# A change to a kernel

A Trainium2 kernel in raw Bass. Each change is traced through the code before it is run; then its result is given, and at the end why.

## The inputs

From the reference program:

~~~python
D_MODEL = 1024
BATCH = 1
SEQ = 512
DEPTH = 2
HEAD_DIM = 64
HGRN_WIDTH = D_MODEL // 4
HGRN_HEADS = HGRN_WIDTH // HEAD_DIM
HGRN_CHUNK = 64
FOURIER_WIDTH = D_MODEL // 4
FOURIER_GROUPS = FOURIER_WIDTH // HEAD_DIM
ATTN_WIDTH = D_MODEL // 2
ATTN_HEADS = ATTN_WIDTH // HEAD_DIM
MIX_WIDTH = HGRN_WIDTH + FOURIER_WIDTH + ATTN_WIDTH
DILATED_PATTERNS = ((128, 1), (512, 4), (2048, 16))
ROPE_THETA = 10000.0
D_FF = 4 * D_MODEL
RMS_EPS = 1e-6
NEG_BIG = -1e30
IN_SPLITS = (HGRN_WIDTH, HGRN_WIDTH, HGRN_WIDTH, HGRN_WIDTH, HGRN_WIDTH, FOURIER_WIDTH, ATTN_WIDTH, ATTN_WIDTH, ATTN_WIDTH)
IN_WIDTH = sum(IN_SPLITS)
SPLIT_POINTS = [sum(IN_SPLITS[:i + 1]) for i in range(len(IN_SPLITS) - 1)]
DEPTH_2 = 1
RW_HEADS = 8
RW_HEAD_DIM = 64
RW_DIM = RW_HEADS * RW_HEAD_DIM
W_LORA = 64
A_LORA = 64
G_LORA = 128
GN_EPS = 64e-5
MLA_HEADS = 8
QK_NOPE = 64
QK_ROPE = 32
V_HEAD = 64
Q_LORA = 384
KV_LORA = 256
Q_BLOCK = 128
N_GROUPS = 4
EXPERTS_PER_GROUP = 8
TOP_K = 2
def setup_inputs(seed=0):
    out = dict(first_inputs(seed))
    for name, value in second_inputs(seed + 1).items():
        if name != "x":
            out[name + "_2"] = value
    return out
def setup_inputs(seed=0):
    import zlib
    import numpy as np
    out = dict(_drawn_inputs(seed))
    spreads = {}
    factors = {'rw_w_up_2': 18.456,
     'rw_a0_2': 2.843,
     'rw_gn_w_2': 21.872,
     'rw_gn_b_2': 25.311,
     'mla_g_qa_2': 8.0,
     'mla_g_kva_2': 5.657,
     'moe_b_group_2': 19.603,
     'moe_b_router_2': 28.003,
     'final_norm_g_2': 7.765,
     'rw_k_k_2': 3.56,
     'rw_k_a_2': 4.042,
     'ffn_norm_g_2': 6.005}
    for name, (base, spread) in spreads.items():
        noise = np.random.default_rng([zlib.crc32(name.encode()), seed]).standard_normal(out[name].shape)
        drawn = base * np.exp(spread * noise) if base else spread * noise
        out[name] = __import__('jax').numpy.asarray(drawn.astype(out[name].dtype))
    for name, factor in factors.items():
        out[name] = (out[name] * factor).astype(out[name].dtype)
    return out
~~~

## The kernel

This version passes the check below. Parts that the changes do not touch are left out, as marked.

~~~python
from contextlib import ExitStack
import numpy as np
import concourse.bass as bass
from concourse import mybir
F32 = mybir.dt.float32
F32R = mybir.dt.float32r
I32 = mybir.dt.int32
U8 = mybir.dt.uint8
U32 = mybir.dt.uint32
ALU = mybir.AluOpType
ACT = mybir.ActivationFunctionType
AX_X = mybir.AxisListType.X
ADD, SUB, MUL, MAX, MIN = ALU.add, ALU.subtract, ALU.mult, ALU.max, ALU.min
S = 512
D = 1024
SLOT = 2048
UNIT = 1024
NRAW = 2
NUNIT = 3
# ... lines 20 to 51 left out
    def at(self, name, *key):
        return (self.handle(name), 0) if self.counting else (self.handles[name], self.values[name, key])
    def did(self, name, *key, by=1):
        n = self.count[name] = self.count.get(name, 0) + by
        if self.counting:
            assert (name, key) not in self.values, (name, key)
            self.values[name, key] = n
        assert self.values[name, key] == n, (name, key)
        return self.handle(name), by
    def sent(self, name, *key):
        return self.did(name, *key, by=16)
    def last(self, name):
        return self.handle(name), self.count.get(name, 0)
    def mark(self, name, *key):
        self.values[name, key] = self.count[name]
# ... lines 67 to 76 left out
class Eng:
    def __init__(self, raw):
        self.raw, self.seen = raw, {}
    def wait_ge(self, sem, value):
        if value > self.seen.get(sem.name, 0):
            self.seen[sem.name] = value
            self.raw.wait_ge(sem, value)
# ... lines 84 to 86 left out
        return self.raw.matmul(o, i, ident, is_transpose=True, start=True, stop=True)
    def act(self, o, i, f, scale=1.0, bias=None, accum=None):
        if bias is None and accum is None:
            return self.raw.activation(o, i, f, scale=scale)
        if accum is None:
            return self.raw.activation(o, i, f, scale=scale, bias=bias)
        return self.raw.activation(o, i, f, scale=scale, bias=bias, accum_out=accum)
    def tt(self, o, a, b, op):
        return self.raw.tensor_tensor(o, a, b, op)
    def ts(self, o, a, s1, s2, op0, op1=None):
# ... lines 97 to 99 left out
    def stt(self, o, a, s, b, op0, op1):
        return self.raw.scalar_tensor_tensor(o, a, s, b, op0, op1)
    def cp(self, o, a):
        return self.raw.tensor_copy(o, a)
    def recip(self, o, a):
        return self.raw.reciprocal(o, a)
# ... lines 106 to 113 left out
    def fill(self, o, x):
        return self.raw.memset(o, x)
# ... lines 116 to 125 left out
        self.A, self.lo, self.hi = A, lo, hi
    def take(self, n):
        assert self.lo + n <= self.hi, (self.lo, n, self.hi)
        self.lo += n
        return self.A[:, self.lo - n:self.lo]
    def last(self, n):
        self.hi -= n
        assert self.lo <= self.hi
        return self.A[:, self.hi:self.hi + n]
def bcast(ap, axis, n):
    a = ap.unsqueeze(axis)
    shape = list(a.shape)
    shape[axis] = n
    return a.broadcast_to(shape)
def t3(ap, n):
    return ap.rearrange("p (a b) -> p a b", a=n)
# ... lines 142 to 148 left out
    def __init__(self, n, chunks, kind, to=None, j=0, ly=0):
        self.n, self.chunks, self.kind, self.to, self.j, self.ly = n, chunks, kind, to, j, ly
def build(nc, I, out):
    ctx = ExitStack()
    with ctx:
        P = Book(nc, ctx)
        at, did, sent, last, mark = P.at, P.did, P.sent, P.last, P.mark
# ... lines 156 to 160 left out
        small, RSb = sb(ctx, "small", 384), sb(ctx, "RS", S)
        RS = RSb[:, :]
# ... lines 163 to 172 left out
        hdram = nc.dram_tensor("h_rows", (S, D), F32).ap()
        kept = nc.dram_tensor("kept", (20, 128, S), F32).ap()
        ydram = nc.dram_tensor("y_rows", (2 * S, D), F32).ap()
# ... lines 176 to 179 left out
        A_mix = [phase(f"mix{i}", NA)[0] for i in range(2)]
# ... lines 181 to 189 left out
        with ExitStack() as st:
            R_moe = sb(st, "R_moe", (4 + 2 * NSPLIT) * D, F32R)
# ... lines 192 to 196 left out
        def v(name, i=0, n=1):
            o, w = VO[name]
            return V[:, o + i:o + i + n]
        def bk(i):
# ... lines 201 to 207 stand in the diff
        lm, le0, le1, ls = (small[:, 112 + 4 * i:116 + 4 * i] for i in range(4))
        lbs = [small[:, 128:132], small[:, 132:136]]
        oml = [small[:, 136:140], small[:, 140:144]]
        chunks, units = [], []
        lins = []
        def chunk(src, kind="split"):
# ... lines 214 to 218 left out
        def lin(src, kind, to=None, j=0, ly=0):
# ... lines 220 to 223 left out
        def unit(u):
            cs = slice(u % NUNIT * UNIT, (u % NUNIT + 1) * UNIT)
            return WH[:, cs], WL[:, cs]
        class Mix:
            pass
        def mix_memory(ly):
# ... lines 230 to 236 left out
            m.aq2, m.k3, m.L3, m.ag2 = t3(m.aq, 2), t3(m.k2, 4), t3(m.L, 4), t3(m.ag, 2)
            m.ai3, m.u3, m.cq3, m.ck3, m.cv3 = t3(m.ai, 4), t3(m.u, 4), t3(cq, 4), t3(ck, 4), t3(cv, 4)
            m.sg = [m.scratch[:, 0:S], m.scratch[:, S:2 * S]]
            m.B = ar.take(4 * 516)
            m.B3 = m.B.rearrange("p (g j) -> p g j", j=129)
            m.E, m.K, m.Q = m.L[:, 0:2 * S], (m.L[:, 2 * S:4 * S], ar.take(2 * S)), (ar.take(S), ar.take(S))
            m.E8 = m.E.rearrange("p (g t) -> p g t", t=128)
            m.q8 = m.aq.rearrange("p (g t) -> p g t", t=128)
            m.Kt, m.Sc = ar.take(2 * S), ar.take(4 * S)
            m.St, m.dec = ar.take(4 * 2 * 64), small[:, 160:168]
# ... lines 247 to 273 left out
            f.hh, f.hl = t3(R_ffn[ly][:, 0:16 * S], 16), t3(R_ffn[ly][:, 16 * S:32 * S], 16)
# ... lines 275 to 283 left out
        s2 = Mix()
        mo = Mix()
        s2.sum = S_op[1][:, 2 * S:3 * S]
        s2.sq = [S_op[1][:, i * S:(i + 1) * S] for i in (3, 4)]
        ar = Arena(A_sec, 0, NA)
        s2.Z = t3(ar.take(12 * S), 12)
        s2.zr, s2.zk, s2.zv = s2.Z[:, 0:4], s2.Z[:, 4:8], s2.Z[:, 8:12]
        s2.sgd, s2.zwa = ar.take(S), ar.take(S)
        s2.yrw = t3(ar.take(4 * S), 4)
        s2.wa, s2.gu = ar.last(S), ar.last(S)
        shared = ar.lo
        s2.qn = s2.ymla = s2.yrw
        s2.cb = [ar.take(S + 1) for _ in range(2)]
        s2.df = [ar.take(S) for _ in range(2)]
        s2.qd, s2.kvd, s2.kr = t3(ar.take(3 * S), 3), t3(ar.take(2 * S), 2), ar.take(S)
        s2.lat = [s2.qd[:, i, :] for i in range(3)] + [s2.kvd[:, 0, :], s2.kvd[:, 1, :], s2.kr]
        s2.qr, s2.kn, s2.vt = t3(ar.take(2 * S), 2), t3(ar.take(4 * S), 4), t3(ar.take(4 * S), 4)
        s2.scratch, s2.rs1, s2.rt = ar.take(2 * S), ar.take(S), ar.take(S)
        s2.Sb = [s2.scratch[:, 0:S], s2.scratch[:, S:2 * S], s2.rs1, s2.rt]
        s2.PT = [s2.qd[:, i, :] for i in range(3)] + [s2.kvd[:, 0, :]]
        s2.ms, s2.rs, s2.ris = (small[:, 256 + 32 * i:288 + 32 * i] for i in range(3))
        s2.tab = [ar.take(S) for _ in range(4)]
        s2.Sb += s2.tab[1:3]
        s2.r1 = ar.take(S)
        ar.lo = shared
        s2.keep = [ar.last(S) for _ in range(2)]
        s2.aa, s2.kkv = t3(ar.take(4 * S), 4), t3(ar.take(4 * S), 4)
        chunks_at = ar.lo
        NB65 = 4 * 8 * 65
        Bw, E1, E2 = ar.take(NB65), ar.take(NB65), ar.take(NB65)
        s2.Bw, s2.E1, s2.E2 = Bw, E1, E2
        s2.B3, s2.E13, s2.E23 = (x.rearrange("p (g j) -> p g j", j=65) for x in (Bw, E1, E2))
        s2.ksq = [E2[:, i * S:(i + 1) * S] for i in range(4)]
        s2.rmask, s2.rn = ar.take(8 * 65), ar.take(S)
        s2.midc, s2.e_in, s2.e_out, s2.e_oi = (small[:, 256 + 32 * i:288 + 32 * i] for i in range(4))
        ar.lo = chunks_at
        s2.tok = [ar.take(S) for _ in range(3)]
        s2.G = {n: ar.take(S) for n in ("AT", "X", "XT", "T1", "ak", "rb", "rk")}
        s2.rhs, s2.sa = s2.zwa[:, 0:256], s2.zwa[:, 256:512]
        s2.S0, s2.id64 = [s2.wa[:, 0:256], s2.wa[:, 256:512]], ar.take(64)
        s2.bonus, s2.gg = t3(ar.take(4 * S), 4), t3(ar.take(4 * S), 4)
        s2.gsq = [s2.G[n] for n in ("AT", "X", "T1", "ak")]
        s2.grn = s2.G["rb"]
        s2.gate, s2.ym = t3(GB[:, :], 16), t3(YM[:, :], 4)
        s2.sq2 = A_sec[:, 8 * S:10 * S]
        s2.tb = [A_sec[:, (18 + i) * S:(19 + i) * S] for i in range(4)]
        W2 = I["w_in2"]
        s2.low = [lin([W2[7 + j, 0]], "lat", [s2.lat[2 * j], s2.lat[2 * j + 1]], j) for j in range(3)]
        s2.shift = [lin([W2[j, 0]], "shift", j=j) for j in (6, 2)]
        s2.qn_c, s2.qr_c, s2.kv_c = chunk(I["qn_up"], "raw"), chunk(I["qr_up"], "raw"), chunk(I["kv_up"], "raw")
        s2.shift += [lin([W2[j, 0]], "shift", j=j) for j in (3, 0, 1, 4, 5)]
        s2.gates = [lin([W2[10 + t, 0]], "keep", 2 * t, j) for j, t in enumerate((4, 5, 6, 7, 0, 1, 2, 3))]
        s2.wm_c, s2.wr2_c = ([chunk(I["wb"][b, j], "raw") for j in range(2)] for b in (1, 0))
        s2.out = [lin([I["w_out2"][j, 0]], "res", (s2.sq2, 5), j) for j in range(4)]
        s2.wr_c = chunk(I["wr"], "raw")
# ... lines 339 to 353 left out
        def sp_first(e):
            for h in range(2):
                cs = slice(h * UNIT, (h + 1) * UNIT)
                e.dma(slot(0)[:, cs], chunks[0][0][:, cs]).then_inc(*(sent("raw0", 0) if h else sent("first")))
                for i in range(4 * h, 4 * h + 4):
                    e.dma(Xt[:, i, :], I["x"][i]).then_inc(*sent(f"in{i}"))
        def act_hi(e, u):
            if u < len(units):
                n, h = units[u]
                e.wait_ge(*(at(f"raw{n % NRAW}", n) if u else at("first")))
# ... lines 364 to 366 left out
        def dve_lo(e, u):
            if u < len(units):
# ... lines 369 to 371 left out
                e.tt(lo, slot(n)[:, h * UNIT:(h + 1) * UNIT], hi.bitcast(F32), SUB).then_inc(*did("w_lo", u))
# ... lines 373 to 405 left out
        def pe_lin(e, l):
            for ci, n in enumerate(l.chunks):
                u0 = chunks[n][2]
                for h in range(2):
# ... lines 410 to 413 left out
                    for m in range(2):
                        if ci + h == 0:
                            clear(e, l, m)
                        for k in range(4):
# ... lines 418 to 420 left out
                            cs = slice(k * 256 + m * 128, k * 256 + (m + 1) * 128)
                            first = ci + h + k == 0
# ... lines 423 to 506 left out
        def dve_made(e, l):
            norm = 2 * l.ly if l.kind == "hid" else 3 if l.kind in ("lat", "shift", "keep") else 2 * l.ly - 1
            for m in range(2):
# ... lines 510 to 526 left out
                elif l.kind == "hid":
# ... lines 528 to 530 left out
                    e.tt(f.rl[m], ps, RS, MUL).then_inc(*did("lin_dve", "ps", l.n, m))
                elif l.kind == "shift":
# ... lines 533 to 535 left out
                    e.tt(s2.cb[m][:, 1:S + 1], ps, RS, MUL).then_inc(*did("lin_dve", "ps", l.n, m))
                elif l.kind == "lat":
                    e.tt(l.to[m], ps, RS, MUL).then_inc(*did("lin_dve", "ps", l.n, m))
                elif l.kind == "keep":
                    if l.j:
                        e.wait_ge(*at(f"kept{m}", l.j - 1))
                    e.tt(s2.keep[m], ps, RS, MUL).then_inc(*did("lin_dve", "ps", l.n, m))
            for m in range(2):
# ... lines 544 to 554 left out
                elif l.kind == "hid":
                    f, half = l.to
                    e.wait_ge(*at("lin_dve", "ps", l.n, m))
                    e.stt(f.rl[m], f.rl[m], 0.0, f.rl[m], MAX, MUL).then_inc(*did("ffn_dve", l.ly, half, "sq", 2 * l.j + m))
                elif l.kind == "shift":
# ... lines 560 to 562 left out
                    e.tt(s2.df[m], cb[:, 0:S], cb[:, 1:S + 1], SUB).then_inc(*did("lin_dve", "df", l.n, m))
                    e.wait_ge(*at("lin_dve", "df", l.n, m))
                    e.stt(dst, s2.df[m], v("mu", i), cb[:, 1:S + 1], MUL, ADD).then_inc(*did("lin_dve", "z", l.n, m))
                elif l.kind == "res" and l.to[1] is not None:
                    dve_next(e, l.to[1], 2 * l.j + m)
            if l.kind == "hid":
                f, half = l.to
                for m in range(2):
                    t = 2 * l.j + m
                    e.wait_ge(*at("ffn_act", l.ly, half, "hi", t))
                    e.tt(f.hl[:, t, :], f.rl[m], f.hh[:, t, :].bitcast(F32), SUB).then_inc(
                        *did("ffn_dve", l.ly, half, "lo", t))
        def dve_next(e, n, i):
            hi, lo, w = following(n, i)
            if lo is not None:
                e.wait_ge(*at("nrm_act", n, "hi", i))
                e.stt(lo, Xt[:, i, :], w, hi.bitcast(F32), MUL, SUB).then_inc(*did("nrm_dve", n, "lo", i))
        def pool_made(e, l):
            if l.kind == "res" and l.to[1] is not None:
                sq, n = l.to
                for m in range(2):
                    i = 2 * l.j + m
                    if 0 < i < (7 if n == 5 else 6):
                        e.wait_ge(*at("nrm_act", n, "sq", i))
                        if i > 1:
                            e.wait_ge(*at("nrm_pool", n, "add", i - 1))
                        e.tt(RS, RS, sq[:, m * S:(m + 1) * S], ADD).then_inc(*did("nrm_pool", n, "add", i))
                    if n == 3 and i:
                        e.wait_ge(*at("nrm_act", "mix", "sq", i))
                        if i > 1:
                            e.wait_ge(*at("nrm_pool", "mix", "add", i - 1))
                        e.tt(s2.sum, s2.sum, s2.sq[m], ADD).then_inc(*did("nrm_pool", "mix", "add", i))
# ... lines 595 to 622 left out
        def pe_sum8(e, n, tmp):
            for i in range(8):
                e.wait_ge(*at("nrm_act", n, "sq", i))
                e.mm(bk(7), c("ones"), tmp[:, i % 2 * S:(i % 2 + 1) * S], i == 0, i == 7).then_inc(
                    *did("nrm_pe", n, "sum", i))
        def act_square8(e, n, tmp):
            for i in range(8):
                if i >= 2:
                    e.wait_ge(*at("nrm_pe", n, "sum", i - 2))
                e.act(tmp[:, i % 2 * S:(i % 2 + 1) * S], Xt[:, i, :], ACT.Square).then_inc(*did("nrm_act", n, "sq", i))
            e.wait_ge(*at("nrm_pe", n, "sum", 7))
            e.act(RS, bk(7), ACT.Sqrt, 1.0 / D, eps).then_inc(*did("nrm_act", n, "root"))
        def pe_sum(e, n, sq):
            e.wait_ge(*at("nrm_pool", n, "add", 5))
            e.mm(bk(7), c("ones"), RS, True, False)
            e.wait_ge(*at("nrm_act", n, "sq", 6))
            e.mm(bk(7), c("ones"), sq[:, 0:S], False, False)
            e.wait_ge(*at("nrm_act", n, "sq", 7))
            e.mm(bk(7), c("ones"), sq[:, S:2 * S], False, True).then_inc(*did("nrm_pe", n, "sum"))
        def act_root(e, n):
            act_to(e, RS, n)
        def dve_inverse(e, n):
            e.wait_ge(*at("nrm_act", n, "root"))
            e.recip(RS, RS).then_inc(*did("nrm_dve", n, "rs"))
        def dve_column(e, n):
            e.wait_ge(*at("nrm_pe", n, "col"))
            e.cp(rcol, bk(7)[:, 0:4]).then_inc(*did("nrm_dve", n, "col"))
        def pe_column(e, n):
            e.wait_ge(*at("nrm_dve", n, "rs"))
            for k in range(4):
                t = e.mm(bk(7)[:, k:k + 1], RS[0:1, k * 128:(k + 1) * 128], c("ones")[0:1, 0:1])
            t.then_inc(*did("nrm_pe", n, "col"))
        def between(steps, **parts):
            for i, _ in enumerate(steps):
                if i % 2 and f"s{i // 2}" in parts:
# ... lines 658 to 666 stand in the diff
        def pe_twice(e):
            pe_sum(e, 3, mixes[1].ffn.scratch)
# ... lines 669 to 685 stand in the diff
            def __init__(self, banks, name):
                self.banks, self.name, self.n = banks, name, 0
            def next(self):
                self.n += 1
                return self.n - 1, bk(self.banks[(self.n - 1) % len(self.banks)])
# ... lines 691 to 701 left out
        def halves(ap, l, second, lo=0):
# ... lines 703 to 708 left out
        def rec_pe(e, x):
# ... lines 710 to 712 left out
            for dr in range(2):
# ... lines 714 to 773 left out
                for hp in range(2):
                    e.wait_ge(*freed(turn))
                    _, b = turn.next()
                    for ch in range(4):
                        cs, inter = slice(ch * 128, (ch + 1) * 128), ch != order[0]
# ... lines 779 to 794 left out
            t.then_inc(*did("rec_pe", ly, "sum"))
            yield
            e.wait_ge(*at("rec_dve", ly, "ri"))
            for hp in range(2):
                e.wait_ge(*freed(turn))
                _, b = turn.next()
                e.mm(b, c("hexp")[32 * hp:32 * hp + 32, :], x.E[32 * hp:32 * hp + 32, 0:S]).then_inc(
# ... lines 802 to 892 left out
        def rec_dve(e, x):
# ... lines 894 to 903 left out
            for dr in range(2):
                Bd, sh = x.B3[:, dr * 8:dr * 8 + 8, :], 1 - dr
                def apart(l):
                    w = 2 ** l
                    mid = Bd[:, :, w:w + 128 - 2 * w + 1:2 * w] if l < 6 else Bd[:, :, 64:65]
                    mid = bcast(mid, 3, w)
# ... lines 910 to 1146 left out
        def att_dve(e, ly, m, klen, mask, scale, evac, B=ATT):
            for p in range(19):
# ... lines 1149 to 1157 left out
                if 1 <= p < 17:
                    kl = klen((p - 1) % 4)
                    for hh in range(2):
                        e.wait_ge(*at("att_act", ly, "e", p - 1, hh))
                        e.recip(col(m.ris, p - 1, hh), col(m.rs, p - 1, hh)).then_inc(*did("att_dve", ly, "r", p - 1, hh))
# ... lines 1163 to 1188 left out
        def first_square(e, i):
# ... lines 1190 to 1192 left out
            e.act(o, Xt[:, i, :], ACT.Square).then_inc(*did("nrm_act", -1, "sq", i))
# ... lines 1194 to 1208 left out
        def win_dve(e, x):
            def evac(e, hp):
                e.wait_ge(*at("att_act", x.ly, "hi", hp))
                e.tt(HLt[:, 4 + hp, :], bk(7), HHt[:, 4 + hp, :].bitcast(F32), SUB).then_inc(*did("att_dve", x.ly, "lo", hp))
# ... lines 1213 to 1219 left out
            if x.ly == 0:
                steps["s0"], steps["s2"] = first_angles, lambda: next(angles)
                angles = dve_tables(e, 64, x.tab, c("invf64"))
# ... lines 1223 to 1231 left out
        def dve_tables(e, key, tab, invf):
            pi, ang, n, r = tab
            e.wait_ge(*at("pos", key))
            e.cp(ang, pi.bitcast(I32)).then_inc(*did("tab_dve", key, "p"))
# ... lines 1236 to 1242 left out
            for name, q, x in (("sin", 0.0, r), ("cos", 0.25, pi)):
# ... lines 1244 to 1247 left out
                e.ts(n, n, MAGIC, None, SUB).then_inc(*did("tab_dve", key, name, 2))
                e.wait_ge(*last("tab_dve"))
                e.stt(x, n, -c1, ang, MUL, ADD).then_inc(*did("tab_dve", key, name, 3))
                for i, cc in enumerate((c2, c3)):
                    e.wait_ge(*last("tab_dve"))
                    e.stt(x, n, -cc, x, MUL, ADD).then_inc(*did("tab_dve", key, name, 4 + i))
# ... lines 1254 to 1265 left out
        LD = float(-np.exp(-0.5))
        def of_chunk(x, ch):
# ... lines 1268 to 1273 stand in the diff
        def rw_pe(e):
            turn = Turn(RW, "rw")
# ... lines 1276 to 1313 left out
            e.wait_ge(*at("rw_dve", "rn"))
            for j in range(4):
                b = bank()
                e.mm(b, c("hexp")[32 * j:32 * j + 32, :], s2.rn[32 * j:32 * j + 32, :]).then_inc(*did("rw_pe", "kb", j))
# ... lines 1318 to 1322 left out
            e.wait_ge(*at("rw_dve", "first"))
            for m in range(2):
                e.wait_ge(*at("lin_dve", "z", s2.shift[-1].n, m))
            for dc in range(4):
                def scores(name, l, r):
                    both_halves(parts(bank()), feat(l, dc), feat(r, dc)).then_inc(*did("rw_pe", dc, name))
                def tokens(i, src):
                    b = parts(bank())
                    for i2, x in enumerate(feat(src, dc)):
# ... lines 1332 to 1337 stand in the diff
                for l in range(1, 6):
                    e.wait_ge(*at("rw_dve", dc, "X", l - 1))
                    both_halves(parts(bank()), parts(G["AT"]), parts(G["X"])).then_inc(*did("rw_pe", dc, "t", l))
                    if l == 1:
                        e.wait_ge(*at("rw_dve", "scaled"))
                        scores("ak", s2.zk, s2.kkv)
                    elif l == 2:
                        scores("rb", s2.aa, s2.zr)
                    elif l == 3:
                        scores("rk", s2.zk, s2.zr)
                    elif l == 4:
                        tokens(0, s2.aa)
                        tokens(1, s2.zk)
# ... lines 1351 to 1358 left out
                for c2 in range(2):
# ... lines 1360 to 1365 left out
                    summed(parts(bank(), 0, 4), (parts(G["ak"], o, 4), V), (of_one(s2.kkv, ch), parts(S0, 0, 4))).then_inc(
                        *did("rw_pe", "r", ch))
                    b = bank()
                    if c2 == 0:
                        e.wait_ge(*at("rw_dve", "gp", dc))
                        e.mm(b, c("ones64"), s2.bonus[:, dc, :]).then_inc(*did("rw_pe", "gp", dc))
# ... lines 1372 to 1383 left out
                    e.wait_ge(*at("rw_dve", dc, "rk"))
# ... lines 1385 to 1403 left out
        def rw_act(e):
# ... lines 1405 to 1413 left out
            for j in range(4):
                n, b = turn.next()
                e.wait_ge(*at("rw_pe", "w", j))
                e.act(s2.E13[:, j * 8:(j + 1) * 8, 1:65], t3(b, 8), ACT.Sigmoid, 1.0, v("w0", j)).then_inc(*read("rw_act", turn, n))
# ... lines 1418 to 1420 left out
                e.act(s2.aa[:, j, :], b, ACT.Sigmoid, 1.0, v("a0", j)).then_inc(*read("rw_act", turn, n))
# ... lines 1422 to 1424 left out
            for j in range(4):
                e.wait_ge(*at("lin_dve", "z", s2.shift[1 + j // 2].n, j % 2))
                e.act(s2.ksq[j], s2.zk[:, j, :], ACT.Square, v("kk", j)).then_inc(*did("rw_act", "ksq", j))
            n, b = turn.next()
            e.wait_ge(*at("rw_pe", "kn"))
            e.act(s2.rn, b, ACT.Sqrt).then_inc(*read("rw_act", turn, n))
            mark("rw_act", "kn")
            yield
            for _ in range(2):
# ... lines 1434 to 1444 stand in the diff
                    n, b = turn.next()
                    e.wait_ge(*at("rw_pe", dc, "tok", i))
# ... lines 1447 to 1453 left out
                for l in range(1, 6):
# ... lines 1455 to 1458 left out
                    elif dc:
# ... lines 1460 to 1464 left out
                    elif l == 4:
# ... lines 1466 to 1473 left out
                for c2 in range(2):
# ... lines 1475 to 1479 left out
                    e.act(s2.rhs, b[:, 0:256], ACT.Copy).then_inc(*read("rw_act", turn, n))
                    mark("rw_act", "r", ch)
                    n, b = turn.next()
                    if c2:
                        e.wait_ge(*at("rw_pe", "gg", dc))
                        e.act(s2.gg[:, dc, :], b, ACT.Copy).then_inc(*read("rw_act", turn, n))
                    yield
                    n, b = turn.next()
                    e.wait_ge(*at("rw_pe", "sa", ch))
                    if ch:
# ... lines 1490 to 1499 left out
                    e.act(s2.yrw[:, :, ch * 64:(ch + 1) * 64], t3(b[:, 0:256], 4), ACT.Copy).then_inc(*read("rw_act", turn, n))
# ... lines 1501 to 1510 left out
            e.act(s2.grn, b, ACT.Sqrt, 1.0 / 64, gneps).then_inc(*read("rw_act", turn, n))
# ... lines 1512 to 1516 left out
        def rw_pool(e):
            e.wait_ge(*at("nrm_act", 3, "root"))
            for m in range(2):
                e.fill(s2.cb[m][:, 0:1], 0.0).then_inc(*did("sh_pool", "edge", m))
            e.wait_ge(*at("att_dve", "ml", "lo", 3))
            e.fill(s2.rmask, 1.0).then_inc(*did("rw_pool", "ones"))
            e.fill(s2.E13[:, :, 0:1], 0.0)
            e.wait_ge(*at("rw_pool", "ones"))
            e.fill(t3(s2.rmask, 8)[:, :, 0:1], 0.0).then_inc(*did("rw_pool", "edge"))
            e.wait_ge(*at("rw_dve", "scaled"))
            e.fill(s2.S0[0], 0.0).then_inc(*did("rw_pool", "s0"))
            yield
        def rw_dve(e):
            turn = Turn(RW, "rw")
            G = s2.G
            def step(ins, *key):
                ins.then_inc(*did("rw_dve", *key))
                e.wait_ge(*last("rw_dve"))
            def eight(x):
                return t3(x, 8)
            e.wait_ge(*at("rw_pool", "edge"))
            for j in range(4):
# ... lines 1539 to 1541 left out
                cs = slice(j * 520, (j + 1) * 520)
                e.scan(s2.Bw[:, cs], s2.rmask, s2.E1[:, cs]).then_inc(*did("rw_dve", "scan", j))
# ... lines 1544 to 1547 left out
            step(e.ts(s2.rn, s2.rn, 1e-12, None, MAX), "rm")
            e.recip(s2.rn, s2.rn).then_inc(*did("rw_dve", "rn"))
            yield
            for j0 in (0, 2):
                for j in (j0, j0 + 1):
                    n, b = turn.next()
                    e.wait_ge(*at("rw_pe", "kb", j))
                    e.stt(s2.kkv[:, j, :], s2.zk[:, j, :], v("kk", j), b, MUL, MUL).then_inc(*read("rw_dve", turn, n))
                    e.wait_ge(*at("rw_act", "a", j))
                    e.ts(s2.ksq[j], s2.aa[:, j, :], -1.0, v("ka", j), ADD, MUL).then_inc(*did("rw_dve", "f", j))
                for j in (j0, j0 + 1):
                    e.wait_ge(*at("rw_dve", "f", j))
# ... lines 1560 to 1584 stand in the diff
                    e.wait_ge(*at("rw_pe", dc, name))
                    if dc:
                        e.wait_ge(*at("rw_pe", "y", 2 * dc - 1))
                    e.tt(eight(G[name]), eight(b), bcast(c(mask), 1, 8), MUL).then_inc(*read("rw_dve", turn, n))
                    mark("rw_dve", dc, name)
                if dc:
                    e.wait_ge(*at("rw_pe", "sa", 2 * dc - 1))
                else:
                    for m in range(2):
                        e.wait_ge(*at("lin_dve", "z", s2.shift[-1].n, m))
                for name in ("XT", "X"):
                    e.cp(eight(G[name]), bcast(s2.id64, 1, 8)).then_inc(*did("rw_dve", dc, "i", name))
                n, b = turn.next()
                e.wait_ge(*at("rw_pe", dc, "AT"))
                e.tt(eight(G["AT"]), eight(b), bcast(c("strict64"), 1, 8), MUL)
# ... lines 1600 to 1605 left out
                mark("rw_dve", dc, "XT", 0)
                yield
                for l in range(1, 6):
# ... lines 1609 to 1616 stand in the diff
                        scores("rk", "incl64")
                    elif l == 4:
                        turn.next()
# ... lines 1620 to 1626 left out
                        e.pred(eight(G["X"]), half_mask(1, l), eight(b)).then_inc(*read("rw_dve", turn, n))
                        mark("rw_dve", dc, "X", l)
                    n, b = turn.next()
# ... lines 1630 to 1635 stand in the diff
                    turn.next()
                    n, b = turn.next()
                    if c2 == 0:
                        e.wait_ge(*at("rw_pe", "gp", dc))
                        e.tt(s2.bonus[:, dc, :], b, s2.zv[:, dc, :], MUL).then_inc(*read("rw_dve", turn, n))
# ... lines 1641 to 1646 left out
                    if ch < 7:
# ... lines 1648 to 1656 left out
                        e.tt(t3(S1, 4), t3(S1, 4), bcast(of_chunk(s2.e_oi, ch), 2, 64), MUL).then_inc(*did("rw_dve", "s0", ch + 1))
                    yield
            for j in range(4):
# ... lines 1660 to 1663 left out
                e.stt(y, b, -1.0 / 64, y, MUL, ADD).then_inc(*read("rw_dve", turn, n))
# ... lines 1665 to 1668 left out
            e.recip(s2.grn, s2.grn).then_inc(*did("rw_dve", "grn"))
            yield
            for j in range(4):
# ... lines 1672 to 1674 left out
                e.stt(y, y, v("gnw", j), b, MUL, MUL).then_inc(*read("rw_dve", turn, n))
                e.wait_ge(*last("rw_dve"))
                step(e.stt(y, y, v("gnb", j), s2.bonus[:, j, :], ADD, ADD), "g2", j)
                e.tt(y, y, s2.gg[:, j, :], MUL).then_inc(*did("rw_dve", "gn", j))
            yield
# ... lines 1680 to 1688 stand in the diff
        def ml_pe(e):
            turn = Turn(ML, "ml")
            def bank():
                e.wait_ge(*freed(turn))
                return turn.next()[1]
            for key, src, nt, width, wname, rs, first in ml_norms():
                b = bank()
                for i in range(nt):
# ... lines 1697 to 1702 stand in the diff
                e.wait_ge(*at(f"raw{n % NRAW}", n))
                for m in range(tiles):
# ... lines 1705 to 1737 left out
            def scores(e, hp, o, qt, kl):
                qs = slice(qt * 128, (qt + 1) * 128)
# ... lines 1740 to 1742 left out
                ends = []
                for hh in range(2):
                    ro = 32 * ((2 * hp + hh) % 4)
                    ends.append(e.mm(o[hh], s2.qr[ro:ro + 32, hp // 2, qs], s2.kr[ro:ro + 32, 0:kl], False, True))
                return ends
# ... lines 1748 to 1753 left out
        def ml_act(e):
            turn = Turn(ML, "ml")
            for key, src, nt, width, wname, rs, first in ml_norms():
                n, b = turn.next()
                for i in range(nt):
                    e.wait_ge(*at("lin_dve", "ps", s2.low[(first + i) // 2].n, (first + i) % 2))
                    if i >= 2:
                        e.wait_ge(*at("ml_pe", key, "sum", i - 2))
                    elif key == "k":
                        e.wait_ge(*at("ml_pe", "q", "sum", 2))
                    e.act(s2.scratch[:, i % 2 * S:(i % 2 + 1) * S], src[:, i, :], ACT.Square).then_inc(
                        *did("ml_act", key, "sq", i))
                e.wait_ge(*at("ml_pe", key, "sum", nt - 1))
                e.act(rs, b, ACT.Sqrt, 1.0 / width, eps).then_inc(*read("ml_act", turn, n))
# ... lines 1768 to 1773 stand in the diff
                e.act(s2.qn[:, m, :], b, ACT.Copy).then_inc(*read("ml_act", turn, n))
            turn.next()
            turn.next()
# ... lines 1777 to 1785 left out
        def ml_dve(e):
# ... lines 1787 to 1790 left out
            for key, src, nt, width, wname, rs, first in ml_norms():
                e.wait_ge(*at("ml_act", key, "root"))
                e.recip(rs, rs).then_inc(*did("ml_dve", key, "rs"))
# ... lines 1794 to 1800 stand in the diff
                n, b = turn.next()
                e.wait_ge(*(at("ml_pe", "qr", m) if m < 1 else at("raw_use", "qr")))
                e.cp(s2.qr[:, m, :], b).then_inc(*read("ml_dve", turn, n))
# ... lines 1804 to 1806 left out
            for m in range(4):
                n, b = turn.next()
                e.wait_ge(*(at("ml_pe", "vt", m) if m < 3 else at("raw_use", "vt")))
                e.cp(s2.vt[:, m, :], b).then_inc(*read("ml_dve", turn, n))
# ... lines 1811 to 1823 left out
            def evac(e, hp):
                e.wait_ge(*at("att_pe", "ml", "o", 4 * hp + 3))
                e.cp(s2.ymla[:, hp, :], bk(7)).then_inc(*did("att_dve", "ml", "lo", hp))
# ... lines 1827 to 1879 left out
        def mrg_dve(e):
            e.wait_ge(*at("kg0"))
            for i in range(9):
# ... lines 1883 to 1890 left out
                if i:
                    e.wait_ge(*at("mrg_act", "hi", i - 1))
                    e.tt(HLt[:, i - 1, :], s2.tb[(i - 1) % 4], HHt[:, i - 1, :].bitcast(F32), SUB).then_inc(
# ... lines 1894 to 1905 left out
        ar = Arena(A_moe, rm.lo, 14336)
        mo.sg, mo.hu, mo.hT = ([ar.take(256) for _ in range(2)] for _ in range(3))
        ar = Arena(A_moe, 20976, NMOE)
        mo.htok = t3(A_moe[:, 20976:20976 + 4 * D], 4)
        mo.Xg, mo.Y = ([ar.take(D) for _ in range(NB)] for _ in range(2))
        ar = Arena(A_moe, 14336, 20976)
# ... lines 1912 to 1919 left out
        mo.r1, mo.r2, mo.root = (ar.take(4) for _ in range(3))
# ... lines 1921 to 1935 left out
        ar = Arena(A_moe, 0, 14336)
# ... lines 1937 to 1968 left out
        def mo_pe(e):
# ... lines 1970 to 2037 left out
            for x in range(32):
                b = bank()
                e.wait_ge(*at("mo_dve", "xt", x))
                for i in range(4):
# ... lines 2042 to 2044 left out
                    for k in range(2):
                        kt, cs = 2 * i + k, slice(k * S, (k + 1) * S)
# ... lines 2047 to 2184 left out
            def step(ins, *key):
                ins.then_inc(*did("mo_dve", *key))
                e.wait_ge(*last("mo_dve"))
# ... lines 2188 to 2336 left out
                def step(ins, *key):
                    ins.then_inc(*did("ov_dve", *key))
                    e.wait_ge(*last("ov_dve"))
# ... lines 2340 to 2381 left out
        def ov_pe(e0):
            many = over(e0)
            with e0.raw.If(many > 0):
                e = inner(e0)
                for j in range(7):
# ... lines 2387 to 2404 left out
                    for n in range(2):
                        for kt in range(2):
                            cs = slice(2 * SLOT + kt * 1024 + n * 512, 2 * SLOT + kt * 1024 + (n + 1) * 512)
# ... lines 2408 to 2434 left out
        def sp_program(e):
# ... lines 2436 to 2440 left out
            for n in range(2, len(chunks)):
                if n == s2.shift[3].chunks[0]:
                    e.wait_ge(*at("nrm_act", 3, "root"))
# ... lines 2444 to 2477 left out
        def sp_second(e):
# ... lines 2479 to 2487 left out
            for first, n in ((8, 4), (12, 4), (0, 8)):
                for i in range(first, first + n):
                    e.dma(s2.gate[:, i, :], kept[4 + i]).then_inc(*sent(f"kg{first}", i))
                mark(f"kg{first}")
        def act_program(e):
# ... lines 2493 to 2495 left out
            e.act(le1, le1, ACT.Exp).then_inc(*did("set_act", "le"))
            def high(i):
                e.wait_ge(*at(f"in{i}"))
                e.act(HHt[:, i, :], Xt[:, i, :], ACT.Copy, v("an0", i)).then_inc(*did("nrm_act", -1, "hi", i))
# ... lines 2500 to 2503 left out
            e.wait_ge(*at("set_pool", "eps"))
# ... lines 2505 to 2516 left out
            wide = between(act_lins(e, s2.low + s2.shift), s0=lambda: act_twice(e), s1=positions,
                           s5=lambda: next(sines), s7=lambda: next(sines))
# ... lines 2519 to 2525 left out
        def dve_program(e):
# ... lines 2527 to 2530 left out
            e.tt(le0, lbv[:, 0, :], lm, SUB)
            e.tt(le1, lbv[:, 1, :], lm, SUB).then_inc(*did("set_dve", "le"))
# ... lines 2533 to 2535 left out
            e.recip(ls, ls).then_inc(*did("set_dve", "li"))
# ... lines 2537 to 2540 left out
            e.tt(lbs[0], le0, le0, SUB)
            e.tt(lbs[1], le0, le1, ADD).then_inc(*did("set_dve", "lb0"))
            e.wait_ge(*last("set_dve"))
            e.tt(lbs[1], lbs[1], le0, SUB).then_inc(*did("set_dve", "lb"))
# ... lines 2545 to 2557 left out
                            s1=lambda: dve_inverse(e, 2 * ly)))
            def scaled(first):
                for i in range(first, first + 4):
# ... lines 2561 to 2567 stand in the diff
            run(dve_lins(e, s2.out))
# ... lines 2569 to 2574 stand in the diff
                if i > 1:
                    e.wait_ge(*at("nrm_pool", -1, "add", i - 1))
                e.tt(RS, RS, mixes[0].scratch[:, i % 2 * S:(i % 2 + 1) * S], ADD).then_inc(*did("nrm_pool", -1, "add", i))
# ... lines 2578 to 2587 left out
        def pe_program(e):
# ... lines 2589 to 2594 left out
            weave(LATENT, m=ml_pe(e), g=between(pe_lins(e, s2.low + s2.shift), s0=lambda: pe_twice(e)))
            weave(RWKV, c=rw_pe(e), g=pe_lins(e, s2.gates), b=latent_pe(e))
# ... lines 2597 to 2730 left out
    I = {k: nc.dram_tensor("in_" + k, a.shape, mybir.dt.from_np(a.dtype), kind="ExternalInput").ap()
         for k, a in arrays.items()}
# ... lines 2733 to 2736 left out
~~~

## The check

Each version is built for the chip and then run in the instruction-level simulator with its race detector on. The run must end, and the outputs must be finite and agree with the reference within bounds. A version can fail by a data race, a semaphore race, a deadlock, NaN or inf, wrong values, a read of memory that it has not written, or a refusal by the build. The simulator fills memory that was never written with NaN and refuses most reads of bytes that still belong to an earlier tile. The race detector takes semaphore waits and drains, with what follows from them, as order. Queue order serves between TensorE's matmuls and transposes, except in the row-tile case below; on another engine it does not order a compute instruction's write after an earlier compute instruction's read, whatever the distance. It also counts as data races, when nothing orders them, two engines on one PSUM bank and 32-partition quadrant, reads included; two matmuls from different row tiles of one tiling mode into one bank and quadrant; and two Pool instructions in which different Q7 cores both read or both write the same 16 partitions, the cores being counted from each operand's start partition. A wait on an engine's compute instruction covers its earlier compute instructions. Most reads of SBUF or PSUM bytes last written under another tensor's name are refused, padding included.

## Change 1, to the kernel above

~~~diff
--- before.py
+++ after.py
@@ -201,7 +201,7 @@
             return psum[:, i, :]
         ident = c("ident")
         Xt, HHt, HLt = t3(X[:, :], 8), t3(HH[:, :], 8), t3(HL[:, :], 8)
-        eps, gneps = small[:, 0:1], small[:, 2:3]
+        eps, gneps, eps2 = small[:, 0:1], small[:, 2:3], small[:, 4:5]
         rcol = small[:, 232:236]
         both = small[:, 236:244]
         lbv = t3(v("lb", 0, 8), 2)
@@ -658,9 +658,9 @@
                     parts[f"s{i // 2}"]()
                 yield
         def act_twice(e):
+            e.wait_ge(*at("nrm_dve", "mix", "mean"))
+            e.act(RS, s2.sum, ACT.Sqrt, 1.0 / D, eps2).then_inc(*did("nrm_act", "mix", "root"))
             act_to(e, s2.r1, 3)
-            e.wait_ge(*at("nrm_dve", "mix", "mean"))
-            e.act(RS, s2.sum, ACT.Sqrt, 1.0 / D, eps).then_inc(*did("nrm_act", "mix", "root"))
         def act_to(e, o, n):
             e.wait_ge(*at("nrm_pe", n, "sum"))
             e.act(o, bk(7), ACT.Sqrt, 1.0 / D, eps).then_inc(*did("nrm_act", n, "root"))
@@ -669,17 +669,17 @@
             e.wait_ge(*at("nrm_pool", "mix", "add", 7))
             e.mm(bk(6), c("ones"), s2.sum).then_inc(*did("nrm_pe", "mix", "sum"))
         def dve_twice(e):
+            e.wait_ge(*at("nrm_pe", 3, "sum"))
+            e.wait_ge(*at("nrm_pe", "mix", "sum"))
+            e.cp(s2.r1, bk(7)).then_inc(*did("nrm_dve", "mix", "m0"))
+            e.wait_ge(*last("nrm_dve"))
+            e.stt(s2.sum, s2.r1, 1e-6, bk(6), MUL, ADD).then_inc(*did("nrm_dve", "mix", "mean"))
+            e.wait_ge(*at("nrm_act", "mix", "root"))
+            e.recip(RS, RS).then_inc(*did("nrm_dve", 3, "rs"))
+        def dve_first(e):
             e.wait_ge(*at("nrm_act", 3, "root"))
             e.recip(s2.r1, s2.r1).then_inc(*did("nrm_dve", 3, "r1"))
             e.wait_ge(*last("nrm_dve"))
-            e.wait_ge(*at("nrm_pe", "mix", "sum"))
-            e.tt(s2.sum, bk(6), s2.r1, MUL).then_inc(*did("nrm_dve", "mix", "m0"))
-            e.wait_ge(*last("nrm_dve"))
-            e.tt(s2.sum, s2.sum, s2.r1, MUL).then_inc(*did("nrm_dve", "mix", "mean"))
-            e.wait_ge(*at("nrm_act", "mix", "root"))
-            e.recip(RS, RS).then_inc(*did("nrm_dve", "mix", "rs"))
-            e.wait_ge(*last("nrm_dve"))
-            e.tt(RS, RS, s2.r1, MUL).then_inc(*did("nrm_dve", 3, "rs"))
         def dve_scaled(e, i):
             e.stt(Xt[:, i, :], Xt[:, i, :], v("fn1", i), s2.r1, MUL, MUL).then_inc(*did("nrm_dve", 3, "x", i))
         class Turn:
@@ -1268,6 +1268,9 @@
             return x.rearrange("p (a c) -> p a c", c=8)[:, :, ch]
         def chunked(x):
             return x.rearrange("p a (c t) -> p (a c) t", c=8)
+        FIRST, REST = slice(0, 2), slice(2, 8)
+        def by_chunk(x):
+            return x.rearrange("p (a c) t -> p a c t", c=8)
         def half_mask(kind, l):
             o = 14 * 128 + (kind * 6 + l) * 64
             return bcast(M8[:, o:o + 64], 1, 8)
@@ -1332,6 +1335,8 @@
                         for lo in (0, 64):
                             t = e.mm(b[i2][lo:lo + 64], x[lo:lo + 64], ident[lo:lo + 64, lo:lo + 64])
                     t.then_inc(*did("rw_pe", dc, "tok", i))
+                if dc == 1:
+                    e.wait_ge(*at("rw_dve", "decayed", 3, True))
                 scores("AT", s2.aa, s2.kkv)
                 scores("X", s2.kkv, s2.aa)
                 yield
@@ -1434,11 +1439,11 @@
                 turn.next()
                 turn.next()
                 yield
-            e.wait_ge(*at("rw_dve", "mid"))
-            e.act(s2.E1, s2.Bw, ACT.Exp, LD).then_inc(*did("rw_act", "e1"))
-            e.act(s2.E2, s2.Bw, ACT.Exp, -LD).then_inc(*did("rw_act", "e2"))
-            yield
-            yield
+            for cs in FIRST, REST:
+                e.wait_ge(*at("rw_dve", "mid", cs is REST))
+                e.act(by_chunk(s2.E13)[:, :, cs], by_chunk(s2.B3)[:, :, cs], ACT.Exp, LD).then_inc(*did("rw_act", "e1", cs is REST))
+                e.act(by_chunk(s2.E23)[:, :, cs], by_chunk(s2.B3)[:, :, cs], ACT.Exp, -LD).then_inc(*did("rw_act", "e2", cs is REST))
+                yield
             yield
             for dc in range(4):
                 def tokens(i):
@@ -1560,25 +1565,38 @@
                     e.stt(s2.zk[:, j, :], s2.ksq[j], 1.0, s2.zk[:, j, :], ADD, MUL)
                     e.stt(s2.aa[:, j, :], s2.kkv[:, j, :], -1.0, s2.aa[:, j, :], MUL, MUL).then_inc(*did("rw_dve", "aa", j))
                 yield
+            def decayed(i, cs):
+                x, E, lo, kind = ((s2.kkv, s2.E13, 0, "e1"), (s2.aa, s2.E23, 1, "e2"), (s2.zk, s2.E23, 1, "e2"),
+                                  (s2.zr, s2.E13, 1, "e1"))[i]
+                e.wait_ge(*at("rw_act", kind, cs is REST))
+                x4 = x.rearrange("p a (c t) -> p a c t", c=8)[:, :, cs]
+                e.tt(x4, x4, by_chunk(E)[:, :, cs, lo:lo + 64], MUL).then_inc(*did("rw_dve", "decayed", i, cs is REST))
             step(e.cp(s2.midc, s2.B3[:, :, 32:33].squeeze(2)), "midc")
-            e.tt(s2.B3, s2.B3, bcast(s2.midc, 2, 65), SUB).then_inc(*did("rw_dve", "mid"))
+            for cs in FIRST, REST:
+                B4 = by_chunk(s2.B3)[:, :, cs]
+                e.tt(B4, B4, bcast(s2.midc.rearrange("p (a c) -> p a c", c=8)[:, :, cs], 3, 65), SUB).then_inc(
+                    *did("rw_dve", "mid", cs is REST))
             yield
             e.wait_ge(*at("rw_dve", "aa", 3))
-            e.wait_ge(*at("rw_act", "e1"))
-            e.tt(chunked(s2.kkv), chunked(s2.kkv), s2.E13[:, :, 0:64], MUL)
-            e.wait_ge(*at("rw_act", "e2"))
-            e.tt(chunked(s2.aa), chunked(s2.aa), s2.E23[:, :, 1:65], MUL).then_inc(*did("rw_dve", "first"))
-            yield
-            e.tt(chunked(s2.zk), chunked(s2.zk), s2.E23[:, :, 1:65], MUL)
+            decayed(0, FIRST)
+            decayed(1, FIRST)
+            mark("rw_dve", "first")
+            step(e.tt(s2.id64, ident[:, 0:64], ident[:, 64:128], ADD), "id64")
+            yield
             for m in range(2):
                 e.wait_ge(*at("lin_dve", "z", s2.shift[4].n, m))
-            e.tt(chunked(s2.zr), chunked(s2.zr), s2.E13[:, :, 1:65], MUL)
-            e.cp(s2.e_in, s2.E23[:, :, 0:1].squeeze(2))
-            step(e.cp(s2.e_out, s2.E13[:, :, 64:65].squeeze(2)), "scaled")
-            e.tt(t3(s2.e_oi, 4)[:, :, 0:7], t3(s2.e_out, 4)[:, :, 0:7], t3(s2.e_in, 4)[:, :, 1:8], MUL).then_inc(
-                *did("rw_dve", "eoi"))
-            step(e.tt(s2.id64, ident[:, 0:64], ident[:, 64:128], ADD), "id64")
-            yield
+            decayed(2, FIRST)
+            decayed(3, FIRST)
+            mark("rw_dve", "scaled")
+            yield
+            def ends():
+                e.cp(s2.e_in, s2.E23[:, :, 0:1].squeeze(2))
+                step(e.cp(s2.e_out, s2.E13[:, :, 64:65].squeeze(2)), "ends")
+                e.tt(t3(s2.e_oi, 4)[:, :, 0:7], t3(s2.e_out, 4)[:, :, 0:7], t3(s2.e_in, 4)[:, :, 1:8], MUL).then_inc(
+                    *did("rw_dve", "eoi"))
+            def bonus(dc):
+                e.stt(s2.bonus[:, dc, :], s2.zr[:, dc, :], v("rk", dc), s2.zk[:, dc, :], MUL, MUL).then_inc(
+                    *did("rw_dve", "gp", dc))
             for dc in range(4):
                 def scores(name, mask):
                     n, b = turn.next()
@@ -1609,8 +1627,8 @@
                     turn.next()
                     if l == 1:
                         scores("ak", "strict64")
-                        e.stt(s2.bonus[:, dc, :], s2.zr[:, dc, :], v("rk", dc), s2.zk[:, dc, :], MUL, MUL).then_inc(
-                            *did("rw_dve", "gp", dc))
+                        if dc:
+                            bonus(dc)
                     elif l == 2:
                         scores("rb", "incl64")
                     elif l == 3:
@@ -1630,6 +1648,12 @@
                     e.wait_ge(*at("rw_pe", dc, "xt", l))
                     e.pred(eight(G["XT"]), half_mask(0, l), eight(b)).then_inc(*read("rw_dve", turn, n))
                     mark("rw_dve", dc, "XT", l)
+                    if dc == 0 and l < 5:
+                        decayed(l - 1, REST)
+                    elif dc == 0:
+                        ends()
+                        e.wait_ge(*at("rw_dve", "decayed", 3, True))
+                        bonus(0)
                     yield
                 for c2 in range(2):
                     ch = 2 * dc + c2
@@ -1680,9 +1704,9 @@
         def filled(pattern, **counts):
             names = iter([name for name in counts for _ in range(counts[name])])
             return "".join(next(names, "") if x == "f" else x for x in pattern)
-        LATENT = "g" * 14 + "mgm" + "g" * 5 + "mgmgg" + "mg" * 17 + "m" * 4
+        LATENT = "g" * 14 + "mgmgm" + "g" * 4 + "mgmgg" + "mg" * 17 + "m" * 4
         STATES = "cfccfcfccf"
-        RWKV = filled("cccfffcfcfcffffcfc" + ("cfcfccfcfc" + STATES) * 2 + "cfcfcccfc" + STATES + "cccccc" + STATES + "cffcffc", g=33, b=8)
+        RWKV = filled("cccfffcfcfcffcfcfc" + ("cfcfccfcfc" + STATES) * 2 + "cfcfcccfc" + STATES + "cccfccc" + STATES + "cffcffc", g=33, b=8)
         ML = (3, 4, 5, 6, 7)
         def ml_norms():
             return (("q", s2.qd, 3, 384.0, "gqa", s2.rs1, 0), ("k", s2.kvd, 2, 256.0, "gkva", s2.rt, 3))
@@ -1697,6 +1721,7 @@
                     e.wait_ge(*at("ml_act", key, "sq", i))
                     e.mm(b, c("ones"), s2.scratch[:, i % 2 * S:(i % 2 + 1) * S], i == 0, i == nt - 1).then_inc(
                         *did("ml_pe", key, "sum", i))
+            yield
             yield
             yield
             for n, width, name, tiles in ((s2.qn_c, 512, "qn", 4), (s2.qr_c, 256, "qr", 2)):
@@ -1768,6 +1793,7 @@
                 mark("ml_act", key, "root")
             yield
             yield
+            yield
             for m in range(4):
                 n, b = turn.next()
                 e.wait_ge(*(at("ml_pe", "qn", m) if m < 3 else at("raw_use", "qn")))
@@ -1794,7 +1820,7 @@
                 e.wait_ge(*last("ml_dve"))
                 for i in range(nt):
                     e.stt(src[:, i, :], src[:, i, :], v(wname, i), rs, MUL, MUL).then_inc(*did("ml_dve", key, "t", i))
-            yield
+                yield
             for _ in range(4):
                 turn.next()
             for m in range(2):
@@ -2561,7 +2587,7 @@
                     dve_scaled(e, i)
             angles = dve_tables(e, 32, s2.tab, c("invf32"))
             wide = between(dve_lins(e, s2.low + s2.shift), s0=lambda: dve_twice(e), s3=lambda: next(angles),
-                           s5=lambda: next(angles), s13=lambda: scaled(0), s16=lambda: scaled(4))
+                           s5=lambda: next(angles), s12=lambda: dve_first(e), s13=lambda: scaled(0), s16=lambda: scaled(4))
             weave(LATENT, m=ml_dve(e), g=wide)
             weave(RWKV, c=rw_dve(e), g=dve_lins(e, s2.gates), b=latent_dve(e))
             mrg_dve(e)
@@ -2569,6 +2595,7 @@
             mo_dve(e)
         def pool_program(e):
             e.fill(eps, 1e-6)
+            e.fill(eps2, 1e-12)
             e.fill(gneps, 64e-5).then_inc(*did("set_pool", "eps"))
             for i in range(1, 6):
                 e.wait_ge(*at("nrm_act", -1, "sq", i))
~~~

### Trace

1. The diff, hunk by hunk.
 - `eps2 = small[:, 4:5]` is a new column, filled with 1e-12 on Pool.
 - `act_twice`: the mix root comes first with bias `eps2`, then the root into `s2.r1`.
 - `dve_twice`: reads bk(7) and bk(6), writes `s2.r1`, `s2.sum`, RS. `dve_first` inverts `s2.r1` at s12.
 - `FIRST, REST` are chunks 0:2 and 2:8, with a `by_chunk` view.
 - `rw_pe`: a wait on `decayed 3 True` at dc == 1.
 - `rw_act`: the exps into E1 and E2 are split in two.
 - `rw_dve`: `mid` and the four decay products are split. The REST products move into dc 0, l = 1..4, `ends()` and `bonus(0)` into l = 5, and `id64` moves up.
 - LATENT, RWKV and the `ml_*` yields are rearranged.

2. Norm algebra. The old result is r1 / sqrt(m·r1²/D + eps), with r1 = 1/sqrt(s/D + eps). That equals 1/sqrt(m/D + 1e-6·s/D + 1e-12). The new `stt(s2.sum, s2.r1, 1e-6, bk(6), MUL, ADD)` followed by Sqrt with scale 1/D and bias `eps2` is the same value. The stt has only one PSUM tensor input, since bk(7) was copied to `s2.r1` first, so the rule of one PSUM tensor per VectorE instruction holds.

3. Is bk(7) read by DVE and ACT at once? DVE reads it in the `m0` copy. ACT reads it only after `at("nrm_dve", "mix", "mean")`, which follows `m0`. The same wait puts DVE's read of `s2.r1` ahead of ACT's write to it. `s2.sum` is overwritten after `at("nrm_pe", "mix", "sum")`, so after PE's read. `dve_first` waits for `nrm_act 3 root` and then for its own last increment, one step before s13 uses `s2.r1`. Closed. `eps2` is filled before the `gneps` fill that carries `set_pool eps`. Whether hidden lines use column 4 is not printed.

4. LATENT: g is 14+1+5+3+17 = 40 before and 14+2+4+3+17 = 40 after; m goes from 25 to 26. `ml_pe` and `ml_act` gain one yield each. `ml_dve` trades one yield for one per key over two keys, also one more. Consistent. RWKV: f stays 41, c goes from 59 to 60, while the printed yields of `rw_act` (three) and `rw_dve` (three) in the changed region keep their number. `weave` is left out, so what the extra letter does cannot be settled. PE, ACT and DVE share the string, so their relative order is kept.

5. Shapes of the split products. `x4` is [p, 4, 2 or 6, 64], and the E slice has element steps 520, 65, 1: three free dims. The `midc` view gets a fourth axis by `bcast(..., 3, 65)`, again three free dims; `apart` already uses such a broadcast. FIRST covers columns 0:128 of each 512, which is what chunks 0 and 1 of dc 0 use. Nothing illegal here.

6. Does `bonus(0)` see complete inputs? It takes all of `zr[:, 0, :]` and `zk[:, 0, :]`, and the wait on `decayed 3 True` covers `decayed 2 True` as well. Is `e_oi` still ordered before the state update on DVE? The `gp` increment comes after `eoi`, PE waits for `gp` before the ones64 matmul, and DVE waits for `rw_pe gp 0` at c2 == 0, before the update. Closed through PE.

7. Does PE touch REST columns before they are scaled? At dc 1 it waits for `decayed 3 True` before `scores("AT", ...)`, and of the four `decayed(…, REST)` products that is the last one DVE issues. Closed for the operands.

8. Lifetime of E1 and E2. They used to be dead before the dc loop; now REST is needed through l = 4, and `ends()` at l = 5. Where do they lie? `chunks_at = ar.lo`, then Bw, E1, E2 of 4·8·65 = 2080 columns each: Bw 0:2080, E1 2080:4160, E2 4160:6240, relative to `chunks_at`. Then `ar.lo = chunks_at` and the arena is handed out again: three `tok` 0:1536, AT 1536:2048, X 2048:2560, XT 2560:3072, T1 3072:3584, ak 3584:4096, rb 4096:4608, rk 4608:5120, id64 5120:5184, bonus 5184:7232. No line of the diff moves these.

9. Does id64 land on live E2 columns? 5120:5184 is E2's columns 960:1024. Groups are 65 wide: group 14 is 910:975, group 15 is 975:1040. With g = 8a + c these are a = 1, c = 6 and 7, both in REST. ACT writes them by `e.act(by_chunk(s2.E23)[:, :, cs], ..., ACT.Exp, -LD)` with cs = REST, incrementing `e2 True`.

10. Is there an order between that write and `step(e.tt(s2.id64, ident[:, 0:64], ident[:, 64:128], ADD), "id64")`? Before it DVE waits for `rw_dve aa 3`, `e1 False` and `e2 False`, all satisfied by ACT's FIRST half. The first DVE wait on `e2 True` is in `decayed(1, REST)`, at l = 2 of dc 0. In the other direction, ACT's REST half waits only for `mid True`, which DVE increments before id64. So the two writes to the same bytes are unordered. In the old order id64 came after every read of E1 and E2, with both exps awaited.

11. Further places. At dc 0 DVE copies id64 into XT (2560:3072) and X (2048:2560), inside E1: columns 0:480 and 480:992, where chunks 2 to 7 of a = 0 are REST. The first `decayed(0, REST)`, at l = 1, then reads E1 after XT and X have replaced its values. The masked ak and rb scores also overwrite E1 and the start of E2. So even on a lucky schedule the decay factors of chunks 2 to 7 are ruined and the values would be wrong.

12. Weighing. The norm rewrite, the operand shapes and the chunk waits hold. The shared memory of E1/E2 with id64, X, XT and the score tiles does not. The first conflict met is the DVE write of id64 against ACT's REST exp into E2, which no wait orders on any schedule. Corrupted values would follow, but the race detector is expected to report first. Forecast: a data race.

Verdict before the run: it fails with a data race (chance of passing: 3 in 100).

### Result

The version failed with a data race.

~~~text
RaceCondition: Single-core race (core 0)
WRITE(A_second) without proper synchronization with prior op WRITE(A_second) which is Activation instruction #760, but this WRITE is only synchronized with Activation instructions through #758.
Prior Instruction I-2172 : ACT Activation out=[dt.float32@A_second_set+17602:[[25104, 128], [520, 4], [1, 390]]] in=[dt.float32@A_second_set+13442:[[25104, 128], [520, 4], [1, 390]], 0, 0.6065306597126334, 0] func=ActivationFunctionType.Exp  update:S[s_rw_act]++1
Current Instruction I-6495 : DVE TensorTensor out=[dt.float32@A_second_set+18432:[[25104, 128], [1, 64]]] in=[dt.float32@C_set:[[2866, 128], [1, 64]], dt.float32@C_set+64:[[2866, 128], [1, 64]]] op=AluOpType.add  update:S[s_rw_dve]++1
~~~

## Trying a fix

Steps 9 and 10: prior `Activation` I-2172 is the REST `e2` write from 17602, E2 starting at 17472; current `TensorTensor` I-6495 writes `id64` at 18432. ACT #760 is unawaited, only #758. E1/E2 need separate storage through `ends()`; Bw must avoid early writes too.

~~~diff
--- before.py
+++ after.py
@@ -311,5 +311,5 @@
         chunks_at = ar.lo
         NB65 = 4 * 8 * 65
-        Bw, E1, E2 = ar.take(NB65), ar.take(NB65), ar.take(NB65)
+        Bw, E1, E2 = ar.take(NB65), ar.last(NB65), ar.last(NB65)
         s2.Bw, s2.E1, s2.E2 = Bw, E1, E2
         s2.B3, s2.E13, s2.E23 = (x.rearrange("p (g j) -> p g j", j=65) for x in (Bw, E1, E2))
@@ -317,7 +317,9 @@
         s2.rmask, s2.rn = ar.take(8 * 65), ar.take(S)
         s2.midc, s2.e_in, s2.e_out, s2.e_oi = (small[:, 256 + 32 * i:288 + 32 * i] for i in range(4))
-        ar.lo = chunks_at
+        ar.lo, ar.hi = chunks_at, ar.hi + 2 * NB65
         s2.tok = [ar.take(S) for _ in range(3)]
-        s2.G = {n: ar.take(S) for n in ("AT", "X", "XT", "T1", "ak", "rb", "rk")}
+        s2.G = {"rk": ar.take(S)}
+        ar.lo = chunks_at + NB65
+        s2.G.update({n: ar.take(S) for n in ("AT", "X", "XT", "T1", "ak", "rb")})
         s2.rhs, s2.sa = s2.zwa[:, 0:256], s2.zwa[:, 256:512]
         s2.S0, s2.id64 = [s2.wa[:, 0:256], s2.wa[:, 256:512]], ar.take(64)
~~~

With a likely NA of 25104, E1 and E2 occupy 18896:23056; id64 ends at 18528. Only `bonus` and `gg` overlap them, after `ends()`. Bw shares only tok and rk, both written after `e2 True` is awaited; that order for tok runs through PE. The arena ends at 22624, below 23056. The main risk is hidden rotary or attention accesses to the memory now used by E1 and E2, then a second fault in the rearranged norm or weave. Chance of passing: 80 in 100.

The patched version passed the check.

The pass confirms that E1 and E2 may live through `ends()` in separate columns. The patch cures the fault by placement alone, adds no wait, and keeps the whole split; nothing ran on a chip. NA rests on left-out lines, and so does the order of the first `gg` write after `ends()`, since PE's `gg` matmul is not printed. AT and the first 32 columns of X had also lain on Bw, which ACT's REST exps still read, and the patch moves both tiles off it; XT never lay on Bw. That part was not tested alone.

## Why change 1 failed

The rule, that another engine's write needs a semaphore wait, comes from the check and the Trainium skill's overview, "What this means for kernel authors". Queue order on one engine says nothing about the other.

Before the change, DVE waited for both whole exps and finished reading E1 and E2 before it wrote `id64`.

A chip would be harmed: either `id64` or the decay factors are lost (not run there).

The trace in hindsight. The forecast was right, on the reported cause; steps 8 to 10 decided it. Step 10 says of three waits "all satisfied by ACT's FIRST half": `aa 3` is incremented by DVE itself; only the two exp waits are ACT's. Step 11 puts X (2048:2560) "inside E1": E1 begins at 2080, so 2048:2080 belong to Bw, and X covers E1 columns 0:480 while XT covers 480:992. The second fault it named, XT, X and the scores over live E1 and E2, was never reached by a run; the patched version lacks it, since none of these tiles shares columns with E1 or E2. Steps 3 and 4 left open column 4 of `small` and `weave`, both on left-out lines; the patched version keeps both, so its simulator pass found no fault there.

To carry over. When part of a buffer's production and use is postponed, list every tensor that the arena places on the same columns, and check that each write to it that is meant to come after that use is still ordered, directly or through another engine, after the buffer's last writer and last reader.
